# A change to a kernel

A Trainium2 kernel in Tile. Each change is traced through the code before it is run; then its result is given, and at the end why.

## The inputs

From the reference program:

~~~python
D_MODEL = 1024
BATCH = 1
SEQ = 2048
DEPTH = 1
HEAD_DIM = 64
A_Q_HEADS = 8
A_KV_HEADS = 2
A_WINDOW = 128
B_GROUPS = ((128, 1), (512, 4), (2048, 16))
B_HEADS_PER_GROUP = 8
A_WIDTH = A_Q_HEADS * HEAD_DIM
B_WIDTH = B_HEADS_PER_GROUP * HEAD_DIM
N_BRANCHES = 2
N_BUCKETS = 32
MAX_DISTANCE = 1024
REL_HEADS = A_Q_HEADS + len(B_GROUPS) * B_HEADS_PER_GROUP
PROJ_SIZES = (A_WIDTH, A_KV_HEADS * HEAD_DIM, A_KV_HEADS * HEAD_DIM,
              len(B_GROUPS) * B_WIDTH, len(B_GROUPS) * B_WIDTH, len(B_GROUPS) * B_WIDTH,
              A_WIDTH, B_WIDTH, N_BRANCHES * D_MODEL)
IN_WIDTH = sum(PROJ_SIZES)
EPS = 1e-6
NEG_INF = -1e30
kernel_name = "hybrid_gated_window_dilated_attention_block"
_drawn_inputs = setup_inputs
def setup_inputs(seed: int = 0) -> dict:
    key = jax.random.key(seed)
    ks = jax.random.split(key, 16)
    f32 = jnp.float32
    x = jax.random.normal(ks[0], (BATCH, SEQ, D_MODEL), f32)
    norm_gain = 1.0 + 0.02 * jax.random.normal(ks[1], (DEPTH, D_MODEL), f32)
    w_in = jax.random.normal(ks[2], (DEPTH, D_MODEL, IN_WIDTH), f32) * D_MODEL ** -0.5
    q_norm_a = 1.0 + 0.02 * jax.random.normal(ks[3], (DEPTH, HEAD_DIM), f32)
    k_norm_a = 1.0 + 0.02 * jax.random.normal(ks[4], (DEPTH, HEAD_DIM), f32)
    q_norm_b = 1.0 + 0.02 * jax.random.normal(ks[5], (DEPTH, HEAD_DIM), f32)
    k_norm_b = 1.0 + 0.02 * jax.random.normal(ks[6], (DEPTH, HEAD_DIM), f32)
    sink_a = 0.5 * jax.random.normal(ks[7], (DEPTH, A_Q_HEADS), f32)
    rel_bias = 0.5 * jax.random.normal(ks[8], (N_BUCKETS, REL_HEADS), f32)
    w_branch_a = jax.random.normal(ks[9], (DEPTH, A_WIDTH, D_MODEL), f32) * A_WIDTH ** -0.5
    w_branch_b = jax.random.normal(ks[10], (DEPTH, B_WIDTH, D_MODEL), f32) * B_WIDTH ** -0.5
    b_merge = 0.1 * jax.random.normal(ks[11], (DEPTH, N_BRANCHES, D_MODEL), f32)
    w_out = jax.random.normal(ks[12], (DEPTH, D_MODEL, D_MODEL), f32) * D_MODEL ** -0.5
    return {"x": x, "norm_gain": norm_gain, "w_in": w_in, "q_norm_a": q_norm_a,
            "k_norm_a": k_norm_a, "q_norm_b": q_norm_b, "k_norm_b": k_norm_b,
            "sink_a": sink_a, "rel_bias": rel_bias, "w_branch_a": w_branch_a,
            "w_branch_b": w_branch_b, "b_merge": b_merge, "w_out": w_out}
def setup_inputs(seed=0):
    import zlib
    import numpy as np
    out = dict(_drawn_inputs(seed))
    spreads = {}
    factors = {'norm_gain': 8.0,
     'q_norm_a': 8.0,
     'k_norm_a': 8.0,
     'q_norm_b': 8.0,
     'k_norm_b': 8.0,
     'sink_a': 8.0,
     'rel_bias': 3.027,
     'b_merge': 8.0}
    for name, (base, spread) in spreads.items():
        noise = np.random.default_rng([zlib.crc32(name.encode()), seed]).standard_normal(out[name].shape)
        drawn = base * np.exp(spread * noise) if base else spread * noise
        out[name] = jnp.asarray(drawn.astype(out[name].dtype))
    for name, factor in factors.items():
        out[name] = (out[name] * factor).astype(out[name].dtype)
    return out
~~~

## The kernel

This version passes the check below. Parts that the changes do not touch are left out, as marked.

~~~python
from contextlib import ExitStack
import heapq
import numpy as np
import concourse.bass as bass
import concourse.tile as tile
from concourse import mybir
from concourse.masks import make_identity
F32 = mybir.dt.float32
F16 = mybir.dt.float16
I32 = mybir.dt.int32
AF = mybir.ActivationFunctionType
OP = mybir.AluOpType
AX = mybir.AxisListType
PSUM = bass.MemoryType.PSUM
# ... lines 15 to 19 left out
HD = 64
# ... lines 21 to 35 left out
        us.append(("B", p, 2))
        us.append(("B", p, 0))
    return us
UNITS = unit_order()
NU = len(UNITS)
NPAIR = 8 * NU
V_ONES = 0.077
EVAC = (0.015, 0.025, 0.099)
NORM = (0.028, 0.136, 0.32, 0.626, 0.744, 0.904, 0.962, 1.033, 1.118)
LS = 2.887
LAGS = {'A': (-0.21, 0.002, 0.019, 0.144, 0.276, 0.337, 0.417), 'B': (-0.156, -0.001, 0.042, 0.169, 0.19, 0.379, 0.525)}
LV = {'A': 1.111, 'B': 1.829}
OUT = 0.007
B_LAST = 0.763
DRAIN = 0.8
A_MERGE = (0.085, 0.258, 0.51, 0.671, 1.503, 0.761)
B_MERGE = (-0.037, 0.133, 0.333, 0.507, 0.665, 1.053)
Y_PART = (-0.097, 0.483, 0.709, 0.893, 0.943)
GATE = (-0.123, -0.064, 0.329)
W_STEP = (0.1, 0.465, 1.9, 0.445, 4.197, 0.146, 0.342)
W_MAX = (3.762, 3.892)
G_PREP = (5.907, 6.882, 7.102, 7.671, 7.712, 7.812, 7.942)
N_PREP = (6.3, 7.15, 7.753)
B_GAP = (0.25, 0.138, 0.231)
Y_MAX = (0.026, 0.815, 0.839)
X_SQ = (5.098, 1.401, 9.779, 2.051)
X_CH = (9.3, 2.65, 1.024, 0.955, 1.155, 1.305)
X_ST = (1.3, 0.179)
X_G = (7.5, 15.282, 45.87)
X_GP = (2.1, 5.694, 7.094, 7.694, 8.894, 10.194)
X_W = (14.0, 38.0, 48.0, 1.1, 4.8, 5.2, 6.3, 0.6, 50.255)
X_WARM = (24, 16, 16, 16, 12)
X_TH = (0.8, 2.173, 3.5)
T_Y = (2.0, 0.8, 1.6, 1.5, 4.0, 26.0, 0.5, 1.3, 2.1, 1.6, 2.0)
T_P = ((0, 0.0, 0.03), (1, 3.0, 50.0), (2, 56.0, 75.0), (3, 82.0, 102.0), (4, 108.5, 128.3))
T_O = ((0, 62.0, 84.0), (1, 136.4, 154.0), (2, 136.9, 164.6), (3, 183.9, 190.0))
T_G = (143.4, 174.8, 176.0, 177.4)
T_S = (2.0, 11.0, 0.85, 1.6, 0.75, 1.5, 0.9, 1.3, 0.8)
T_H = (157.4, 2.0, 0.02)
T_GATE = (0.1, 0.1, 0.9, 1.0, 1.0)
T_W = (0.3, 5.5, 1.1, 8.5, 0.9, 14.0, 14.7, 16.2, 0.9, 0.8)
T_B = (20.0, 6.5, 1.55, 0.8)
T_BR = (7.0, 0.95, 20.0, 9.0, 34.0)
T_A = (0.3, 0.2, 1.5, 0.8, 1.2)
T_M = (16.0, 14.0, 2.0, 2.0, 1.0)
T_OUT = (0.1, 0.1, 1.431, 2.0)
# ... lines 82 to 88 stand in the diff
def block_kernel(tc, x, w_units, w_gate, w_mrg, w_brn, w_out, w_bra, gain, qkg, sink, bias_a, bias_b, b_merge, out):
    nc = tc.nc
    V = nc.vector
    A = nc.scalar
    G = nc.gpsimd
    T = nc.tensor
    es = ExitStack()
    cst = es.enter_context(tc.tile_pool(name="cst", bufs=1))
    xs = ExitStack()
    xp = xs.enter_context(tc.tile_pool(name="xp", bufs=1, side="right"))
    wp = es.enter_context(tc.tile_pool(name="wp", bufs=2))
    us = es.enter_context(tc.tile_pool(name="us", bufs=1))
    main = ExitStack()
    sm = main.enter_context(tc.tile_pool(name="sm", bufs=4))
    ubuf = us.tile([128, 192], F32, name="ubuf")
    ucount = [0]
    def ucol():
        ucount[0] += 1
        return ubuf[:, ucount[0] - 1:ucount[0]]
    dr = es.enter_context(tc.tile_pool(name="dr", bufs=1, space=DRAM))
    done = set()
    idf = cst.tile([128, 128], F32, name="idf")
    make_identity(nc, idf[:])
    ones = cst.tile([128, 128], F32, name="ones")
    V.memset(ones[:], 1.0)
    XH = xp.tile([128, NCH, SE], F16, name="XH")
    XL = xp.tile([128, NCH, SE], F16, name="XL")
    gn = cst.tile([128, NCH], F32, name="gn")
    def pow2(mx, name):
        m = sm.tile([128, 1], F32, name="pw_m")
        V.tensor_scalar(m[:], mx, 2.0 ** -14, None, OP.max)
        p = sm.tile([128, 1], F32, name="pw_p")
        V.tensor_scalar(p[:].bitcast(I32), m[:].bitcast(I32), 0x7F800000, None, OP.bitwise_and)
        r = sm.tile([128, 1], F32, name="pw_r")
        V.reciprocal(r[:], p[:])
        s = ucol()
        inv = ucol()
        V.tensor_scalar(s[:], r[:], 2.0 ** 14, None, OP.mult)
        V.tensor_scalar(inv[:], p[:], 2.0 ** -14, None, OP.mult)
        return s, inv
    wtiles = {}
    def raw_tile():
        return wp.tile([128, NCH, 384], F32, name="wraw", bufs=1)
    def w_load(u, parts=(0, 1, 2, 3)):
        if u not in wtiles:
            wtiles[u] = [raw_tile()]
# ... lines 135 to 138 left out
    def gains(raw, c0, n):
        v = raw[:, c0:c0 + 2, :n]
        G.tensor_tensor(v, v, gn[:, c0:c0 + 2].unsqueeze(2).to_broadcast([128, 2, n]), OP.mult)
    def w_gain(u, i):
        gains(wtiles[u][0], 2 * i, 384 if u < NU else 256)
    held = [False, True]
# ... lines 145 to 147 left out
        held[0] = held[1]
# ... lines 149 to 152 left out
        held[0] = False
# ... lines 154 to 172 left out
    def w_sum(u):
        ps = norm_sum(wtiles[u][3][:])
        if ps is None:
# ... lines 176 to 180 left out
        wtiles[u] = [raw, s, inv, wh, wl]
    def w_hi(u, i):
        n = 384 if u < NU else 256
        raw, s, inv, wh, wl = wtiles[u]
        c = slice(2 * i, 2 * i + 2)
        A.activation(wh[:, c, :n], raw[:, c, :n], AF.Copy, scale=s[:])
    def w_lo(u, i):
        n = 384 if u < NU else 256
        raw, s, inv, wh, wl = wtiles[u]
        c = slice(2 * i, 2 * i + 2)
        V.scalar_tensor_tensor(wl[:, c, :n], raw[:, c, :n], s[:], wh[:, c, :n], OP.mult, OP.subtract)
        if i == 3:
            done.add(("w", u))
    def w_scale(u):
        for i in range(4):
            w_gain(u, i)
            w_square(u, i)
        for f in (w_sum, w_pow):
            f(u)
    def w_split(u):
        for i in range(4):
            w_hi(u, i)
            w_lo(u, i)
    def rs_guess(a, n):
        y = sm.tile([128, 10], F32, name="rs_y")
        V.tensor_scalar(y[:, :n].bitcast(I32), a.bitcast(I32), -0.5, float(0x5F3759DF), OP.mult, OP.add)
        return y[:, :n]
    def rs_newton(a, yv, r, n, pool):
        t = sm.tile([128, 10], F32, name="rs_t")
        tv = t[:, :n]
        for i in range(3):
            if pool:
                G.tensor_tensor(tv, yv, yv, OP.mult)
                G.tensor_tensor(tv, tv, a, OP.mult)
                G.tensor_scalar(tv, tv, -0.5, 1.5, OP.mult, OP.add)
                G.tensor_tensor(r if i == 2 else yv, tv, yv, OP.mult)
                continue
            V.tensor_tensor(tv, yv, yv, OP.mult)
            V.scalar_tensor_tensor(tv, tv, -0.5, a, OP.mult, OP.mult)
            V.scalar_tensor_tensor(r if i == 2 else yv, tv, 1.5, yv, OP.add, OP.mult)
    zd = [dr.tile([2, S, 132], F32, name=f"zd{p}") for p in range(4)]
    ytd = [dr.tile([128, S], F32, name=f"ytd{c}") for c in range(8)]
    gtd = [dr.tile([128, S], F32, name=f"gtd{c}") for c in range(8)]
    mgd = {k: dr.tile([128, S], F32, name=f"mgd{k}") for k in range(16)}
    ymx = us.tile([128, 32], F32, name="ymx")
# ... lines 226 to 235 stand in the diff
        for f in tproj_list(ps, wh, wl, c0, q, nch, XHt, XLt, ch0):
            f()
    def tproj_list(ps, wh, wl, c0, q, nch=NCH, XHt=XH, XLt=XL, ch0=0):
        n = 3 * nch
        ts = slice(512 * q, 512 * q + 512)
        out = []
        for ch in range(ch0, ch0 + nch):
            for w, xx in ((wh, XHt), (wh, XLt), (wl, XHt)):
                i = len(out)
                out.append(lambda w=w, xx=xx, ch=ch, i=i: T.matmul(
                    ps[:], lhsT=w[:, ch, c0:c0 + 128], rhs=xx[:, ch, ts], start=(i == 0), stop=(i == n - 1)))
        return out
    gw = {}
    def g_load(c, raw=None, parts=(0, 1)):
        if raw is None:
            raw = sp0.tile([128, NCH, 128], F32, name="graw", bufs=2)[:]
        for i in parts:
            nc.sync.dma_start(out=raw[:, 4 * i:4 * i + 4, :], in_=w_gate[c][:, 4 * i:4 * i + 4, :])
        gw[c] = [raw]
    def g_gain(c, i):
        v = gw[c][0][:, 4 * i:4 * i + 4, :]
        G.tensor_tensor(v, v, gn[:, 4 * i:4 * i + 4].unsqueeze(2).to_broadcast([128, 4, 128]), OP.mult)
    def g_square(c):
        pool = gp if c > 1 else sp0
        bufs = 1 if c > 1 else 2
        gh = pool.tile([128, NCH, 128], F16, name="gh", bufs=bufs)
        gl = pool.tile([128, NCH, 128], F16, name="gl", bufs=bufs)
        sq = sm.tile([128, 1], F32, name="gsq")
        A.activation(gh[:], gw[c][0], AF.Square, accum_out=sq[:])
        gw[c] += [gh, gl, sq]
    def g_sum(c):
        ps = norm_sum(gw[c][3][:], 1)
        if ps is None:
            return False
        gw[c][3] = ps
    def g_pow(c):
        raw, gh, gl, ps = gw[c]
        s, inv = norm_pow(ps)
        ih = ucol()
        V.tensor_scalar(ih[:], inv[:], 0.5 / SX, None, OP.mult)
        gw[c] = (gh, gl, ih, raw, s)
    def g_hi(c):
        gh, gl, ih, raw, s = gw[c]
        A.activation(gh[:], raw, AF.Copy, scale=s[:])
    def g_lo(c):
# ... lines 281 to 287 left out
        ps = pj_p.tile([128, 512], F32, name="pj")
        return tproj_list(ps, gh, gl, 0, q), gate_steps(ps, c, q, ih, m)
    def gate_steps(ps, c, q, ih, m):
        th = []
        def tanh():
            th.append(gp.tile([128, 512], F32, name="yo", bufs=3))
            if m is None:
# ... lines 295 to 298 left out
        def gate():
            if m is None:
                V.scalar_tensor_tensor(th[0][:], th[0][:], 1.0, ps[:], OP.add, OP.mult)
        def store():
            d = gtd[c] if m is None else mgd[m]
# ... lines 304 to 307 left out
    def at(t, f, *args):
        seq[0] += 1
        heapq.heappush(heap, (t, seq[0], f, args))
    now = [0.0]
    def until(t):
        while heap and heap[0][0] <= t:
            now[0], _, f, args = heapq.heappop(heap)
            f(*args)
    def chain(steps):
        steps = sorted(steps, key=lambda e: e[0])
        done = [0]
        def go(k):
            if done[0] < k or steps[k][1](*steps[k][2:]) is False:
# ... lines 321 to 323 left out
        for k, e in enumerate(steps):
            at(e[0], go, k)
    st = ExitStack()
    sp0 = st.enter_context(tc.tile_pool(name="sp0", bufs=1))
# ... lines 328 to 363 left out
    def x_turn(t, h):
        xps[t, h] = ps = s_p.tile([128, 4, 128], F32, name="s")
# ... lines 366 to 390 left out
    def warm(n):
        ps = pv_p.tile([128, 512], F32, name="pv")
        v = ones[:].bitcast(F16)
        for _ in range(n):
# ... lines 395 to 425 left out
    for c in range(3):
# ... lines 427 to 429 left out
        chain([(b + X_GP[0] * i, g_gain, c, i) for i in range(2)]
              + [(b + d, f, c) for d, f in zip(X_GP[1:], (g_square, g_sum, g_pow, g_hi, g_lo))])
    at(X_W[0], w_load, 0)
    steps = [(X_W[2] + X_W[4], w_sum, 0), (X_W[2] + X_W[5], w_pow, 0)]
    for i in range(4):
        steps += [(X_W[1] + 1.9 * i, w_gain, 0, i), (X_W[2] + X_W[3] * i, w_square, 0, i),
                  (X_W[2] + X_W[6] + X_W[3] * i, w_hi, 0, i), (X_W[2] + X_W[6] + X_W[7] + X_W[3] * i, w_lo, 0, i)]
    chain(steps)
# ... lines 438 to 458 left out
    wk = main.enter_context(tc.tile_pool(name="wk", bufs=2, reuse_waits="tile"))
    bp = main.enter_context(tc.tile_pool(name="bp", bufs=1, reuse_waits="tile"))
    def xclass(X, g, r):
        return X[:].rearrange("p c (j d) -> p c d j", d=DIL[g])[:, :, r, :]
    class Unit:
        def __init__(self, u):
            self.kind, self.idx, self.g = UNITS[u]
# ... lines 466 to 468 left out
            if self.kind == "A":
# ... lines 470 to 475 left out
            self.br = 0 if self.kind == "A" else 1
            self.shift = self.kind == "B" and self.n > 1
            self.v, self.kq, self.kt, self.t = {}, {}, {}, {}
            if self.kind == "A" or self.g == 0:
                self.nm = us.tile([128, NT, self.nq], F32, name=f"nm{self.kind}", bufs=2)
# ... lines 481 to 490 left out
        def bias_load(self):
            big = self.u % 2 == 0
            b = bp.tile([128, 4, N_BIAS_A] if big else [128, 4, 128], F32, name=f"b{self.u % 2}")
            if self.kind == "A":
# ... lines 495 to 501 left out
    def drain(t):
        return min(t, NPAIR + 1 + DRAIN * (t - NPAIR - 1))
# ... lines 504 to 506 left out
    class Pair:
# ... lines 508 to 511 left out
        def matmuls(self, i):
            un, (r, c) = self.un, self.subsets[i]
            self.ps[i] = ps = pj_p.tile([128, 512], F32, name="pj")
            out = []
            h, lo = subset(0, un.g, r, c, not un.shift), subset(1, un.g, r, c, not un.shift)
            k = 0
            for ch in range(NCH):
                for lhs, rhs in ((h, un.wh), (h, un.wl), (lo, un.wh)):
# ... lines 520 to 523 left out
        def plan(self, e):
            for i in range(2):
                at(e[i] - V_ONES, self.v_ones, i)
                for d, f in zip(EVAC, (self.evac_qk, self.v_hi, self.v_lo)):
                    at(e[i] + d, f, i)
            steps = (self.square, self.stats, self.newton, self.scale, self.gain, self.hi, self.lo, self.swap, self.turn)
            for d, f in zip(NORM, steps):
                at(e[1] + d, f)
# ... lines 532 to 536 left out
        def v_ones(self, i):
# ... lines 538 to 540 left out
            else:
                vt = wk.tile([128, 2, 130], F16, name="vt", bufs=VT_BUFS)
# ... lines 543 to 555 left out
        def square(self):
            n = 2 * self.nh * HD
            w = self.nw = 4 if self.un.kind == "B" else 6
            sp = wk.tile([128, 2 * 2 * 6 * HD], F16, name="spl")
            self.sp = sp[:, :4 * w * HD].rearrange("p (a b c d) -> p a b c d", a=2, b=2, d=HD)
            self.sq = sp[:].bitcast(F32)
# ... lines 562 to 582 left out
        def hi(self):
            n = 2 * self.nh
            self.q = self.rw[:, :n * HD].rearrange("p (s h e) -> p s h e", s=2, e=HD)
            A.activation(self.sp[:, :, 0, :self.nh, :], self.q, AF.Copy)
        def lo(self):
            sp, nh = self.sp, self.nh
            V.tensor_tensor(sp[:, :, 1, :nh, :], self.q, sp[:, :, 0, :nh, :], OP.subtract)
        def swap(self):
            if self.nw > self.nh:
                for i in range(2):
                    G.tensor_copy(self.sp[:, i, :, 5, :], self.sp[:, i, :, 4, :])
        def turn(self):
            un, nw = self.un, self.nw
            def turned(out, i, rows=slice(0, 128)):
                nc.sync.dma_start_transpose(out=out, in_=self.sp[rows, i].rearrange("p a b c -> p (a b c)"))
            if not un.shift:
                t = wk.tile([128, 2048], F16, name="kq", bufs=KQ_BUFS)[:, :256 * nw].rearrange("p (a b) -> p a b", a=nw)
                for i, s in enumerate(self.subsets):
                    turned(t[:, :, 128 * i:128 * i + 128], i)
                    un.kq[s] = t, 128 * i
                return
            for i, (r, c) in enumerate(self.subsets):
                m, b = divmod(un.n * r + c, 4)
                if b == 0:
                    un.kt[m] = wk.tile([128, 2048], F16, name="kq", bufs=KQ_BUFS)[:].rearrange("p (a b) -> p a b", a=4)
                    if c == 0 and un.n > 4:
                        un.ke = wk.tile([128, 4, 128], F16, name="kqe", bufs=1)
                        turned(un.ke[:, :, 64:128], i, slice(0, 64))
                    else:
                        turned(un.kt[m if c == 0 else m - 1][:, :, 448:512], i, slice(0, 64))
                    turned(un.kt[m][:, :, 0:64], i, slice(64, 128))
                else:
                    turned(un.kt[m][:, :, 128 * b - 64:128 * b + 64], i)
                if c == un.n - 1 and un.n > 4:
                    turned(un.ke[:, :, 0:64], i, slice(64, 128))
    class Item:
        def __init__(self, un, r, i, h0):
            self.un, self.r, self.i, self.h0 = un, r, i, h0
            n = un.n
            self.p0 = 0
            if un.kind == "A":
                cs = [c for c in (i - 1, i, i + 1) if 0 <= c < n]
                self.W = 128 * len(cs)
                self.b0 = 128 * (cs[0] - i + 1)
            elif n == 1:
                cs = [0]
                self.W = 128
                self.b0 = 64
            else:
                cs = [i, (i + 1) % n]
                self.W = 256 if 0 < i < n - 1 else 192
                self.b0 = self.p0 = 0 if i else 64
            self.segs = [(r, c) for c in cs]
# ... lines 636 to 643 stand in the diff
                at(v - .05, self.z_load)
            at(v, self.values)
            at(v + OUT, self.out, v + OUT)
        def room(self):
            un, W, w = self.un, self.W, self.width
            pr = wk.tile([128, 768], F32, name="pr")
            self.pr = pr[:, :2 * w]
            self.pv = self.pr.rearrange("p (h w) -> p h w", h=2)
# ... lines 652 to 661 stand in the diff
                for i, (a, b) in enumerate(((0, 0), (0, 1), (1, 0))):
                    for j in range(2):
                        rows = slice(64 * j, 64 * j + 64)
                        T.matmul(self.sv[j][:, o:o + w], lhsT=q[0][rows, nb * a + (self.h0 + j) // 2, q[1]:q[1] + 128],
                                 rhs=kt[rows, nb * b + nb - 1, k0:k0 + w], start=(i == 0), stop=(i == 2))
                o += w
            assert o == self.W
        def operands(self):
            un, r, i, n = self.un, self.r, self.i, self.un.n
            if not un.shift:
                keys = []
                for s in self.segs:
                    t, o = un.kq[s]
                    if keys and keys[-1][0] is t:
                        keys[-1] = t, keys[-1][1], keys[-1][2] + 128
                    else:
                        keys.append((t, o, 128))
                return un.kq[r, i], keys
            m, b = divmod(n * r + i, 4)
            t = un.kt[m]
            q = (t, 128 * b) if i < 15 else (un.ke, 0)
            if b == 0:
                return q, ([(un.kt[m - 1], 448, 64)] if i else []) + [(t, 0, 192)]
            if b < 3:
                return q, [(t, 128 * b - 64, 256)]
            if i == 15:
                return q, [(t, 320, 128), (un.ke, 64, 64)]
            return q, [(t, 320, 192)] + ([(un.kt[m + 1], 0, 64)] if i < n - 1 else [])
        def stat(self, j):
            un = self.un
            if un.kind == "A" or un.g == 0:
                return un.nm[:, self.i, self.h0 + j:self.h0 + j + 1]
            return self.z[:, j, 65:66]
        def maxima(self):
            un, W = self.un, self.W
            if not (un.kind == "A" or un.g == 0):
                self.z = wk.tile([128, 2, 66], F32, name="z", bufs=6)
            for j in range(2):
                V.tensor_tensor_reduce(out=self.pv[:, j, self.p0:self.p0 + W], in0=self.sv[j],
                                       in1=un.bias[:, self.h0 + j, self.b0:self.b0 + W],
                                       scale=ISIG[un.br][:], scalar=3.0e38, op0=OP.add, op1=OP.min,
                                       accum_out=self.stat(j))
        def exps(self):
            for j in range(2):
                v = self.pv[:, j, self.p0:self.p0 + self.W]
                A.activation(v, v, AF.Exp, bias=self.stat(j), scale=-1.0)
        def hi(self):
            n = 2 * len(self.segs)
            self.sp = wk.tile([128, 1536], F16, name="p2", bufs=3)[:, :256 * n]
            A.activation(self.sp[:, :128 * n], self.pr, AF.Copy, scale=PSC)
        def lo(self):
            n = 2 * len(self.segs)
            V.scalar_tensor_tensor(self.sp[:, 128 * n:], self.pr, PSC, self.sp[:, :128 * n], OP.mult, OP.subtract)
        def turn(self):
            n = 2 * len(self.segs)
            pt = wk.tile([128, 1536], F16, name="pt16", bufs=PT_BUFS)[:, :256 * n]
            pt = pt.rearrange("p (a b) -> p a b", b=128)
            nc.sync.dma_start_transpose(out=pt, in_=self.sp)
            self.ph, self.pl = pt[:, :n, :], pt[:, n:, :]
        def values(self):
            un, n = self.un, len(self.segs)
            self.po = pv_p.tile([128, 2, 72], F32, name="pv")
            for j in range(2):
                vh = 0 if un.kind == "A" else j
                for k, (p, c0, w) in enumerate(((self.ph, 0, HD + 1), (self.ph, 66, HD), (self.pl, 0, HD + 1))):
                    for s, key in enumerate(self.segs):
                        T.matmul(self.po[:, j, :w], lhsT=p[:, n * j + s, :], rhs=un.v[key][:, vh, c0:c0 + w],
                                 start=(k == 0 and s == 0), stop=(k == 2 and s == n - 1))
        def z_load(self):
            un, q = self.un, self.i // 2
            assert all(("z", un.idx, g, r, i) in done for g in (1, 2) for r in range(DIL[g]) for i in range(16 // DIL[g]))
            un.t[q] = zz = wk.tile([128, 3, 2, 2, 66], F32, name="zz")
            for gg in range(2):
                nc.sync.dma_start(
                    out=zz[:, 1 + gg],
                    in_=zd[un.idx][gg, 256 * q:256 * q + 256, :].rearrange("(b p) (h f) -> p b h f", p=128, h=2))
        def out(self, T0):
            un = self.un
            if un.kind == "A":
                q, b = divmod(self.i, 4)
                if q not in un.t:
                    un.t[q] = wk.tile([128, 4, 4, 66], F32, name="zz")
                A.activation(un.t[q][:, b, self.h0:self.h0 + 2, 0:65], self.po[:, :, 0:65], AF.Copy)
                if b == 3 and self.h0 == 2:
                    a_merge(T0, un, un.t[q], q)
            elif un.g == 0:
                q, b = divmod(self.i, 2)
                A.activation(un.t[q][:, 0, b, :, 0:65], self.po[:, :, 0:65], AF.Copy)
                if b == 1:
                    b_merge_q(T0, un, un.t[q], q)
            else:
                A.activation(self.z[:, :, 0:65], self.po[:, :, 0:65], AF.Copy)
                at(T0 + .1, self.z_store)
        def z_store(self):
            un = self.un
            dst = zd[un.idx][un.g - 1].rearrange("(j d) f -> d j f", d=un.d)[
# ... lines 758 to 763 stand in the diff
        def load(self):
            assert ("gt", self.chunk, self.q) in done
            self.o = gp.tile([128, 512], F32, name="yo", bufs=3)
            nc.sync.dma_start(out=self.o[:], in_=gtd[self.chunk][:, 512 * self.q:512 * self.q + 512])
        def plan(self, t):
            steps = [(t + d, f) for d, f in zip(Y_PART, (self.load, self.turn, self.gate, self.top, self.store))]
            if self.q == 3:
                steps += [(t + Y_PART[3] + d, f) for d, f in zip(Y_MAX, (self.max1, self.max2, self.max3))]
            chain(steps)
        def turn(self):
            if held[0]:
                return False
            held[0] = True
            self.ps = pt_p.tile([128, 512], F32, name="pt")
            for b in range(4):
                T.transpose(self.ps[:, 128 * b:128 * b + 128], self.y[:, b, :], idf[:])
        def gate(self):
            held[0] = False
            V.scalar_tensor_tensor(self.o[:], self.ps[:], gw[self.chunk][2][:], self.o[:],
                                   OP.mult, OP.mult)
        def top(self):
            k = 4 * self.chunk + self.q
            V.tensor_reduce(ymx[:, k:k + 1], self.o[:], AX.X, OP.max, apply_absolute_value=True)
        def store(self):
            nc.sync.dma_start(out=ytd[self.chunk][:, 512 * self.q:512 * self.q + 512], in_=self.o[:])
        def max1(self):
            self.m = sm.tile([128, 1], F32, name="ym")
            V.tensor_reduce(self.m[:], ymx[:, 4 * self.chunk:4 * self.chunk + 4], AX.X, OP.max)
            V.tensor_tensor(self.m[:], self.m[:], self.m[:], OP.mult)
        def max2(self):
            ps = norm_sum(self.m[:], 1)
            if ps is None:
                return False
            self.m = ps
        def max3(self):
            ys[self.chunk], yi[self.chunk] = norm_pow(self.m)
    def a_merge(t, un, za, q):
        j = un.idx
        nm, den = un.nm[:, 4 * q:4 * q + 4, :], za[:, :, :, 64]
        sh = [128, 4, 4]
        n2, e1, e2 = (sm.tile(sh, F32, name=f"am_{k}", bufs=2) for k in "nef")
        sd = sm.tile(sh, F32, name="am_sd", bufs=2)
        def exponents():
            V.tensor_tensor(n2[:], nm, nsnk[:, 4 * j:4 * j + 4].unsqueeze(1).to_broadcast(sh), OP.min)
            V.tensor_tensor(e1[:], n2[:], nm, OP.subtract)
            V.tensor_tensor(e2[:], n2[:], snk[:, 4 * j:4 * j + 4].unsqueeze(1).to_broadcast(sh), OP.add)
        def exps():
# ... lines 811 to 817 left out
        def product(c):
# ... lines 819 to 821 left out
            YPart(2 * j + c, q, y[:].rearrange("p b h e -> p b (h e)")).plan(t + A_MERGE[3 + c] + A_MERGE[5])
        for d, f in zip(A_MERGE, (exponents, exps, factors)):
# ... lines 824 to 826 left out
    def b_merge_q(t, un, zz, q):
# ... lines 828 to 840 left out
        def exps():
# ... lines 842 to 853 left out
        def sums():
# ... lines 855 to 859 left out
            if q % 2:
                YPart(4 + j, q // 2, un.y).plan(t + B_MERGE[5] * (B_LAST if t > NPAIR + 1 else 1))
        for d, f in zip(B_MERGE, (collect, exponents, exps, factors, products, sums)):
# ... lines 863 to 871 left out
        nc.sync.dma_start(out=pre[u][1][:, c], in_=w_bra[k, :, c] if k < 4 else w_out[h, :, 4 * i + j, :])
    def piece_square(u, k, half):
        v = pre[u][1][:, 1024 * half:1024 * half + 1024]
        A.activation(v, v, AF.Square, accum_out=psq[:, 2 * k + half:2 * k + half + 1])
    scales = {}
    def piece_sum():
        scales[0] = norm_sum(psq[:], 16)
        return scales[0] is not None
    def piece_pow():
        for k in range(3):
            scales["abo"[k]] = norm_pow(scales[0][:, (0, 4, 8)[k]:(4, 8, 16)[k]])
    imh = ucol()
    def mg_step(q, k):
        ps = pj_p.tile([128, 512], F32, name="pj")
        assert ("w", NU) in done
        return tproj_list(ps, wtiles[NU][3], wtiles[NU][4], 128 * k, q), gate_steps(ps, None, q, imh, 2 * DCS[0] + k)
    ws, fill = {}, {}
    for u in range(NU + 1):
        t = 8 * u
        steps = [(t + W_STEP[0] + B_GAP[0] * i, w_load, u + 1, (i,)) for i in range(4)]
        for i in range(4):
            steps += [(t + W_STEP[2] - W_STEP[6] + W_STEP[3] * i, w_gain, u + 1, i),
                      (t + W_STEP[2] + W_STEP[3] * i, w_square, u + 1, i),
                      (t + W_STEP[4] + W_STEP[3] * i, w_hi, u + 1, i),
                      (t + W_STEP[4] + W_STEP[5] + W_STEP[3] * i, w_lo, u + 1, i)]
        chain(steps + [(t + d, f, u + 1) for d, f in zip(W_MAX, (w_sum, w_pow))])
    for c, u, slots in FILLS:
        for q, k in enumerate(slots):
            fill.setdefault(k, []).append((g_step, c, q))
        if c == 2:
            continue
        t = 8 * u
        at(t + G_PREP[0] - .01, window, u)
        for i in range(2):
            at(t + G_PREP[0] + B_GAP[1] * i, lambda u=u, c=c, i=i: g_load(c, pre[u][0], (i,)))
        chain([(t + G_PREP[1] + .1 * i, g_gain, c, i) for i in range(2)]
              + [(t + d, f, c) for d, f in zip(G_PREP[2:], (g_square, g_sum, g_pow, g_hi, g_lo))])
    for k in range(8):
        u = 3 + k
        t = 8 * u
        if all(w != u for _, w, _ in FILLS):
            at(t + G_PREP[0] - .01, window, u)
        for j in range(4):
            at(t + N_PREP[0] + B_GAP[2] * j, piece_load, u, k, j)
        for half in range(2):
            at(t + N_PREP[1 + half], piece_square, u, k, half)
# ... lines 918 to 924 stand in the diff
        steps = [(f, args) for f, *args in fill.pop(t, [])]
        if u < NU:
            if j == 0:
                un = Unit(u)
                at(t + .02, un.bias_load)
                at(t + .6, un.scales)
                at(t + .9, un.bias_scale)
            subs = [divmod(2 * j + i, un.n) for i in range(2)]
            pair = Pair(un, subs)
            e = [t + 3.9 / (7.8 + 5.2 * len(steps)), t + 7.8 / (7.8 + 5.2 * len(steps))]
# ... lines 935 to 945 stand in the diff
        streams += [(5.2 / (7.8 * (u < NU) + 5.2 * len(steps)), f, None, args) for f, args in steps]
        pos = t
        for share, f, i, args in streams:
            until(pos)
            if args is None:
                mm, after = f(i), ()
            else:
                mm, after = f(*args)
            for k, m in enumerate(mm):
                until(pos + share * k / len(mm))
                m()
            pos += share
            for k, a in enumerate(after):
                at(pos + GATE[k], a)
        until(t + .999)
        if t == NPAIR - 2:
            V.tensor_scalar(imh[:], wtiles[NU][2][:], 0.5 / SX, None, OP.mult)
        t += 1
    main.close()
    sm = es.enter_context(tc.tile_pool(name="sms", bufs=2))
    fin = ExitStack()
    ps_p = fin.enter_context(tc.tile_pool(name="fps", bufs=8, space=PSUM))
    held[1] = False
    norm_bank[0] = lambda: ps_p.tile([128, 512], F32, name="fps")
    wtp = fin.enter_context(tc.tile_pool(name="wt", bufs=1))
    wt = [wtp.tile([128, 7, 4, 512], F16, name=f"wt{k}") for k in range(2)]
    f1s = ExitStack()
    y0 = f1s.enter_context(tc.tile_pool(name="y0", bufs=1))
    yq = f1s.enter_context(tc.tile_pool(name="yq", bufs=4))
    f1 = ExitStack()
    fg = f1.enter_context(tc.tile_pool(name="f1", bufs=2))
    YS = {}
    (sa, ia), (sb, ib), (so, io) = (scales[k] for k in "abo")
    clock = [0.0]
    def job(us, mm):
        until(clock[0])
        for k, m in enumerate(mm):
            until(clock[0] + us * k / len(mm))
            m()
        clock[0] += us
        return clock[0]
    ygs, ypool = {}, [(fg, 6, "fg")]
    def y_load(c, q):
        ygs[c, q] = ypool[0][0].tile([128, 512], F32, name=ypool[0][2], bufs=ypool[0][1])[:]
        nc.sync.dma_start(out=ygs[c, q], in_=ytd[c][:, 512 * q:512 * q + 512])
    def y_hi(c, q):
# ... lines 992 to 995 left out
    def y_part(t, q, ahead, early=None, loaded=0):
        for c in range(8):
            d = T_Y[7] if q == 2 else T_Y[8] if q == 3 else T_Y[2]
            b = t + d * c
            if c >= loaded:
                at(max(t - (T_Y[3] if early is None else early), b - ahead * d) + .001 * c, y_load, c, q)
# ... lines 1002 to 1035 left out
    def split(hi, lo, v, scale):
        return (lambda: A.activation(hi, v, AF.Copy, scale=scale[:]),
                lambda: V.scalar_tensor_tensor(lo, v, scale[:], hi, OP.mult, OP.subtract))
# ... lines 1039 to 1047 left out
    def b_blocks(t0, j):
        b11, b12, b21, b22 = (bw["out", j][:, k, :] for k in range(4))
        sub = {0: (b11, b12, b11), 1: (b12, b22, b12), 3: (b22, b22, b11), 5: (b21, b21, b22)}
        for i, (b, v) in enumerate(((B11, b11), (B22, b22), (B21, b21), (T1, b11), (T3, b12), (T2, b22), (N4, b21))):
            hi, lo = split(wt[0][:, b, j, :], wt[1][:, b, j, :], v, so4)
            at(t0 + T_B[2] * i, hi)
            at(t0 + T_B[2] * i + T_B[3], lambda lo=lo, b=b: (lo(), done.add(("b", j, b))))
# ... lines 1055 to 1110 left out
    def x_sums(t, c):
# ... lines 1112 to 1115 left out
        def hi(v, i):
            A.activation(xsum(i, c)[0], v, AF.Copy, scale=0.25)
        def lo(v, i):
# ... lines 1119 to 1121 left out
        steps = ((whole, v1, c, 1024), (whole, v2, c + 4, 1024), (V.tensor_tensor, v2, v1, v2, OP.add), (hi, v2, 0),
                 (whole, v3, c, 0), (V.tensor_tensor, v1, v3, v1, OP.subtract), (lo, v2, 0), (hi, v1, 2),
                 (V.tensor_tensor, v3, v2, v3, OP.subtract), (hi, v3, 1), (whole, v4, c + 4, 0), (lo, v1, 2),
                 (V.tensor_tensor, v4, v4, v3, OP.subtract), (hi, v4, 3), (lo, v3, 1), (lo, v4, 3))
        for k, (f, *args) in enumerate(steps):
            at(t + T_S[2] * k, f, *args)
    tw = {}
    def w_sums(t, n):
        u = NU + 1 + n
        def begin():
# ... lines 1132 to 1134 left out
            t2 = [yq.tile([128, 512], F32, name="yq")[:].bitcast(F16).rearrange("p (b c d) -> p b c d", b=2, c=4) for _ in range(2)]
# ... lines 1136 to 1150 left out
    def gate_group(n):
# ... lines 1152 to 1188 left out
        steps = ((A11, B11, lambda ps: copy(a, ps, 1.0)), (A12, B21, two), (S1, T1, lambda ps: copy(b, ps, 16.0)),
# ... lines 1190 to 1193 left out
        for k, (x, bl, f) in enumerate(steps):
# ... lines 1195 to 1225 left out
    for n, q in ((0, 1), (0, 3), (group0, 2), (1, 1), (1, 3), (group0, 5), (gate_group(1), 7), (2, 1), (2, 3),
# ... lines 1227 to 1229 left out
        else:
            for _ in range(q):
# ... lines 1232 to 1235 left out
    f2b = f1s.enter_context(tc.tile_pool(name="f2b", bufs=2))
    rs = ExitStack()
    f2 = rs.enter_context(tc.tile_pool(name="f2", bufs=2, side="right"))
    yp = rs.enter_context(tc.tile_pool(name="yp", bufs=1, side="right"))
    rs2 = ExitStack()
    yp2 = rs2.enter_context(tc.tile_pool(name="yp2", bufs=1, side="right"))
    yp3 = rs2.enter_context(tc.tile_pool(name="yp3", bufs=1, side="right"))
# ... lines 1243 to 1246 left out
    def a_blocks(t0, ch, qp):
# ... lines 1248 to 1253 left out
        def put(b, v):
            mm = f2.tile([128, 4, 2, 128], F16, name="mm", bufs=4)
            hi, lo = split(mm[:, :, 0, :], mm[:, :, 1, :], v.rearrange("p (g t) -> p g t", g=4), inv_m)
            hi()
            yield
            lo()
# ... lines 1260 to 1262 left out
        after = {1: (a21, a11, a21, OP.subtract), 2: (t, t, a11, OP.subtract), 4: (a12, a12, t, OP.subtract)}
# ... lines 1264 to 1298 left out
    steps = [(0, 0), (1, 0), (2, 0), (0, 2), (1, 2), (3, 0), (2, 2), (3, 2)] + [(i, q) for p in (4, 6) for q in (0, 2) for i in (p, p + 1)]
    steps += [(i, q) for p in (0, 4) for q in (1, 3) for i in range(p, p + 4)]
    t = clock[0]
    for k in range(3):
        at(t + T_H[2] + T_Y[9] * k, gate_load, BCS[steps[k][0]], steps[k][1])
# ... lines 1304 to 1308 left out
    for k, (i, q) in enumerate(steps):
        e = branch_pair(i, BCS[i], q)
        if k + 3 < len(steps):
            at(e + T_GATE[3], gate_load, BCS[steps[k + 3][0]], steps[k + 3][1])
# ... lines 1313 to 1323 left out
        if k == 15:
            until(clock[0])
            rs2.close()
            mp_ = rs.enter_context(tc.tile_pool(name="mp", bufs=1, side="right"))
# ... lines 1328 to 1331 left out
    f3 = fin.enter_context(tc.tile_pool(name="f3", bufs=2))
# ... lines 1333 to 1347 left out
    def group(g):
# ... lines 1349 to 1382 left out
    for g in range(8):
# ... lines 1384 to 1387 left out
        group(g)
    until(1e9)
    order.close()
    rs.close()
    fin.close()
    es.close()
def _t5_bucket(rel):
    half, exact = 16, 8
    n = np.abs(rel)
    nf = np.maximum(n, exact).astype(np.float64)
    large = exact + (np.log(nf / exact) / np.log(1024 / exact) * (half - exact)).astype(np.int64)
    large = np.minimum(large, half - 1)
    return (rel > 0).astype(np.int64) * half + np.where(n < exact, n, large)
def _bias_index(width, half, stride):
    q = np.arange(128)[:, None]
    rel = np.arange(width)[None, :] - (width - 128) // 2 - q
    return np.where(np.abs(rel) <= half, _t5_bucket(rel * stride), 32)
def _unit_cols(kind, j, g):
    if kind == "A":
        return np.concatenate([np.arange(256 * j, 256 * j + 256), np.arange(512 + 64 * j, 576 + 64 * j),
                               np.arange(640 + 64 * j, 704 + 64 * j)])
    o = 512 * g + 128 * j
    return np.concatenate([np.arange(b + o, b + o + 128) for b in (768, 2304, 3840)])
def _rows(w):
    return w.reshape(-1, 128, w.shape[1]).transpose(1, 0, 2)
def _layout(x, norm_gain, w_in, q_norm_a, k_norm_a, q_norm_b, k_norm_b, sink_a, rel_bias,
            w_branch_a, w_branch_b, b_merge, w_out):
    w = w_in[0]
    w_units = np.stack([_rows(w[:, _unit_cols(*u)]) for u in UNITS])
    cols = [5376 + 128 * c for c in range(8)] + [6400 + 128 * c + 1024 * k for c in (6, 7) for k in range(2)]
    w_gate = np.stack([_rows(w[:, c:c + 128]) for c in cols])
    wb = np.concatenate([w_branch_a[0], w_branch_b[0]], axis=0)
    w_mrg = np.stack([
        _rows(np.concatenate([w[:, 6400 + 128 * c:6528 + 128 * c], w[:, 7424 + 128 * c:7552 + 128 * c]], axis=1))
        for c in DCS[:6]])
    w_brn = np.stack([_rows(np.concatenate([wb[:, 128 * c:128 * c + 128] for c in BCS[i:i + 3] or BCS[:1]], axis=1))
                      for i in (0, 3, 5)])
    w_bra = wb.reshape(4, 128, 2048)
    wo = np.stack([_rows(w_out[0][:, 512 * h:512 * h + 512]) for h in range(2)])
    tab = np.concatenate([rel_bias, np.full((1, rel_bias.shape[1]), -1e30, np.float32)], axis=0)
    ba = tab[_bias_index(N_BIAS_A, 128, 1)][:, :, :8]
    bias_a = ba.transpose(2, 0, 1).reshape(2, 4, 128, N_BIAS_A).transpose(0, 2, 1, 3)
    bias_b = np.stack([tab[_bias_index(N_BIAS_B, 64, DIL[g])][:, :, 8 + 8 * g:16 + 8 * g]
                       .transpose(2, 0, 1).reshape(4, 2, 128, N_BIAS_B).transpose(0, 2, 1, 3)
                       for g in range(3)], axis=1)
    qkg = np.stack([q_norm_a[0], k_norm_a[0], q_norm_b[0], k_norm_b[0]])[None]
    bm = b_merge[0].reshape(2, 8, 128).transpose(2, 0, 1).reshape(128, 16)
    return [x[0], w_units, w_gate, w_mrg, w_brn, wo, w_bra, norm_gain.reshape(NCH, 128).T, qkg, sink_a, bias_a, bias_b, bm]
_INS = ["x", "w_units", "w_gate", "w_mrg", "w_brn", "w_out", "w_bra", "gain", "qkg", "sink", "bias_a", "bias_b", "b_merge"]
# ... lines 1437 to 1443 stand in the diff
        arrays[f"in_{name}_dram"] = a
        args.append(nc.dram_tensor(f"in_{name}_dram", a.shape, mybir.dt.from_np(a.dtype), kind="ExternalInput").ap())
    args.append(nc.dram_tensor("out_0_dram", (S, D), F32, kind="ExternalOutput").ap())
    with tile.TileContext(nc, schedule_with_timeline_sim=True) as tc:
        block_kernel(tc, *args)
    r = _run(nc, [arrays], core_ids=[0])
    return r.results[0]["out_0_dram"].reshape(1, S, D)
~~~

## The check

Each version is built for the chip and then run in the instruction-level simulator with its race detector on. The run must end, and the outputs must be finite and agree with the reference within bounds. A version can fail by a data race, a semaphore race, a deadlock, NaN or inf, wrong values, a read of memory that it has not written, or a refusal by the build. The simulator fills memory that was never written with NaN and refuses most reads of bytes that still belong to an earlier tile. Tile gives a tile its slot at its first write; tiles of one tag take their slots in the order in which the code first writes them, while other ready work may be reordered; a deadlock over slots is found when the kernel is built.

## Change 1, to the kernel above

~~~diff
--- before.py
+++ after.py
@@ -82,7 +82,7 @@
 FILLS = ((2, None, (2, 2, 4, 5)), (3, 0, (8, 9, 10, 12)), (4, 1, (17, 18, 20, 21)), (5, 2, (24, 25, 26, 28)), (6, 3, (32, 35, 37, 38)), (7, 4, (40, 41, 42, 44)), (9, 6, (57, 59, 60, 61)), (10, 7, (64, 65, 66, 68)), (11, 10, (88, 89, 90, 92)), (8, 13, (116, 116, 118, 118)))
 XT_BUFS = 14
 KQ_BUFS = 3
-VT_BUFS = 10
+VT_BUFS = 12
 PT_BUFS = 4
 N_BIAS_A = 384
 N_BIAS_B = 256
@@ -226,10 +226,10 @@
     ys, yi = {}, {}
     gp = main.enter_context(tc.tile_pool(name="gp", bufs=1))
     pj_p = main.enter_context(tc.tile_pool(name="pj", bufs=2, space=PSUM))
-    s_p = main.enter_context(tc.tile_pool(name="sp", bufs=3, space=PSUM))
+    s_p = main.enter_context(tc.tile_pool(name="sp", bufs=4, space=PSUM))
     pt_p = main.enter_context(tc.tile_pool(name="pt", bufs=1, space=PSUM))
     norm_bank = [lambda: pt_p.tile([128, 512], F32, name="pt")]
-    pv_p = main.enter_context(tc.tile_pool(name="pv", bufs=2, space=PSUM))
+    pv_p = main.enter_context(tc.tile_pool(name="pv", bufs=1, space=PSUM))
     order = ExitStack()
     order.enter_context(tc.manual_schedule())
     def tproj(ps, wh, wl, c0, q, nch=NCH, XHt=XH, XLt=XL, ch0=0):
@@ -636,8 +636,8 @@
             self.width = 128 * len(cs)
         def plan(self, s):
             un = self.un
-            steps = (self.room, self.logits, self.maxima, self.exps, self.hi, self.lo, self.turn)
-            for d, f in zip(LAGS[un.kind], steps):
+            steps = (self.room, self.maxima, self.exps, self.hi, self.lo, self.turn)
+            for d, f in zip(LAGS[un.kind][:1] + LAGS[un.kind][2:], steps):
                 at(drain(s + d), f)
             v = drain(s + LV[un.kind])
             if un.kind == "B" and un.g == 0 and self.i % 2 == 0:
@@ -652,10 +652,10 @@
             if W < w:
                 z0 = 0 if self.p0 else W
                 G.memset(self.pv[:, :, z0:z0 + w - W], 0.0)
-        def logits(self):
+        def logits(self, banks, c0):
             un = self.un
             q, keys = self.operands()
-            self.sv = [s_p.tile([128, 512], F32, name="s")[:, :self.W] for _ in range(2)]
+            self.sv = [b[:, c0:c0 + self.W] for b in banks]
             nb = 3 if un.kind == "A" else 2
             o = 0
             for kt, k0, w in keys:
@@ -758,6 +758,13 @@
                 self.r, 128 * self.i:128 * self.i + 128, :]
             nc.sync.dma_start(out=dst, in_=self.z[:].rearrange("p h f -> p (h f)"))
             done.add(("z", un.idx, un.g, self.r, self.i))
+    def logits(items):
+        banks, c0 = None, 0
+        for it in items:
+            if banks is None or c0 + it.W > 512:
+                banks, c0 = [s_p.tile([128, 512], F32, name="s") for _ in range(2)], 0
+            it.logits(banks, c0)
+            c0 += it.W
     class YPart:
         def __init__(self, chunk, q, y):
             self.chunk, self.q, self.y = chunk, q, y
@@ -918,7 +925,7 @@
     chain([(98.0, piece_sum), (98.3, piece_pow)])
     for q in range(4):
         fill.setdefault(NPAIR + q, []).extend((mg_step, q, k) for k in range(2))
-    un, nxt = None, 0.0
+    un, nxt, held_items = None, 0.0, []
     t = 0
     while t < NPAIR or heap or any(k >= t for k in fill):
         u, j = divmod(t, 8)
@@ -935,11 +942,16 @@
             pair.plan(e)
             new = [(r, b) for r, c in subs for b in ([c - 1] if c else []) + ([c] if c == un.n - 1 else [])]
             items = [Item(un, r, b, h0) for r, b in new for h0 in ((0, 2) if un.kind == "A" else (0,))]
-            for it in items:
-                step = .25 if un.kind == "A" else .5
+            step = .25 if un.kind == "A" else .5
+            held_items += items
+            size = 2
+            while len(held_items) >= size:
+                group, held_items = held_items[:size], held_items[size:]
                 nxt = max(nxt, t + LS)
-                it.plan(nxt)
-                nxt += step
+                at(drain(nxt + LAGS[un.kind][1]), logits, group)
+                for it in group:
+                    it.plan(nxt)
+                    nxt += step
             streams = [(e[0] - t, pair.matmuls, 0, None), (e[1] - e[0], pair.matmuls, 1, None)]
         else:
             streams = []
@@ -1437,7 +1449,7 @@
 def kernel(**inputs):
     import concourse.bacc as _bacc
     from concourse.bass_utils import run_bass_kernel_spmd as _run
-    nc = _bacc.Bacc("TRN2", target_bir_lowering=False, num_devices=1)
+    nc = _bacc.Bacc("TRN2", target_bir_lowering=False, num_devices=1, dynamic_dma_scratch_size=1024)
     arrays, args = {}, []
     for name, a in zip(_INS, _layout(**{k: np.asarray(v) for k, v in inputs.items()})):
         a = np.ascontiguousarray(a)
~~~

### Trace

1. The diff, hunk by hunk.
   - `VT_BUFS` 10 to 12: tag `vt` in pool `wk`, 2 × 544 bytes per partition more.
   - `s_p` goes from 3 to 4 banks and `pv_p` from 2 to 1.
   - `plan` drops the per-item logits step and its lag.
   - `logits` takes `banks, c0` and slices `b[:, c0:c0 + self.W]`.
   - A new function `logits(items)` packs a group into pairs of `s` tiles.
   - The main loop gains `held_items`, groups of 2, and one `at(..., logits, group)` per group.
   - `dynamic_dma_scratch_size=1024` is passed to the builder.

2. PSUM total: pj 2 + s 4 + pt 1 + pv 1 = 8 banks, the same as 2+3+1+2. It fits exactly.

3. Do the lags still match their steps? `LAGS[:1] + LAGS[2:]` for A is (-0.21, 0.019, 0.144, 0.276, 0.337, 0.417) against room, maxima, exps, hi, lo, turn. Each step keeps its old lag. Logits run at nxt+0.002 (A) or nxt-0.001 (B), before the first maxima at +0.019 or +0.042, and `drain` keeps order. `self.sv` is set before each reader.

4. Can an item be left over, or grouped with another unit's item?
   - A gives 2, 4, ..., 4, 6 items: always even.
   - B with n=16: pair 0 gives item 0 (held); pair 1 gives 1 and 2, so group (0,1) goes and 2 is held; pair j sends (2j-2, 2j-1); pair 7 adds 13, 14, 15 and sends (12,13), (14,15).
   - n=4: 1 then 3 items, so (0,1), (2,3) at each odd pair.
   - n=1: 2 per pair.
   
   The list is empty at every unit's end, so `un.kind` is always the right one.

5. Packing. A middle items have W=384: 384+384 > 512, so each takes its own two banks, four in all. A edge items: 256+256=512, one pair. B: 192+256=448, 256+256=512, 128+128=256. No slice crosses 512 fp32, which is one 2 KiB bank.

6. Does `start` of the second item damage the first in the shared bank? The Trainium skill's PSUM page says `first_mm` clears the written bits of the bank in the written quadrants, not the data. Each segment's three matmuls finish before the next `start`, and segments use disjoint columns. Nothing accumulates across a clear.

7. Row tiles: rows 0–63 write `sv[0]` and rows 64–127 write `sv[1]`. The same page calls different row tiles in one bank a collision. `banks[0]` receives only j=0 and `banks[1]` only j=1, for both packed items, so each bank sees one row tile until its DVE readers release it. Item 1's maxima come after all the group's matmuls in the code, and the same-bank PE/DVE pair is ordered by tracked dependencies.

8. Slots of `s`. An A group takes 4 tiles; its second maxima is at nxt+0.269 and the next group's logits are at nxt+0.502. For B the second maxima is at +0.542, while the slots return for the group at +2. Every release precedes the reuse in program order.

9. `pv` with one buffer: `values` is at v and `out`, its only reader, at v+0.007. Within one unit the nearest next `values` is 0.25 later, 0.4 in the drain; where an A unit follows a B unit it is 0.032 later, still after `out`. `warm` writes its tile in one loop. Whether there are other x-phase uses, in lines left out, is not shown.

10. Keys: are both items' keys turned when the group runs at t+2.887? The newest subset's `turn` is at e[1]+1.118, at most t+2.118. Yes.

11. `kq`, 3 slots, now held longer. For n=16, `kt[m]` is last read by item 4m+4, in the group of pair 2m+3, at T+2m+5.886. `kt[m+3]` is first written no earlier than T+2m+6+0.43+1.118 = T+2m+7.55. For n=1, pair j's tile is read at j+3.886 (backlog 1.0) and reused at j+4.55 or later. For n=4: 4.886 against 7.55. At the n=16 end, `kt[3]` is read until T+10.886 and its slot returns after T+13. These close.

12. `vt`. For n=1 the items sit at t+3.887 and t+4.387, so values end at t+5.716 and t+6.216. Ten slots would return at about t+5.42: too early. Twelve return at t+6-0.077+e, at least 6.137 and 6.35 even with two fill steps. For n=16, subset 2j is read at j+5.716 and 2j+1 at j+6.216, with the same margins. Subset 0 is also read by item 15, beyond either rotation; the branch before `else: vt = ...` is left out, and the old timing already needed a separate home for it. That old timing for n=4 (values at t0+6.716) needs at least four such slots if they rotate per r; four return at about t0+8.1, after the new t0+7.216.

13. `z_load` asserts the z stores. Assuming a g=2 unit precedes, as the two `append` lines show, its last item is at T+3.387 and stores at T+5.323. Item 0 of g=0 is at T+3.887 and loads at T+5.666. The assert holds.

14. `pr`, `p2`, `pt16`, `z` and `zz` keep their item spacing of 0.25 or 0.5. `pt16` in B: written at s+0.525, read at s+1.829, fourth next at s+2.525.

15. `yo`, 3 slots, in the tail, with YPart shifted. With T=104 the loads fall at 112.179, 113.886, 115.486, 117.086 and the stores 1.04 later. Merge steps, if they share this tag, allocate near t+0.5 and t+0.98. After the load at 113.886, which `sums` pushes only at 113.983, the third following allocation is the one processed at about 115.5, and the store at 114.926 comes first. Ordered. For 115.486 the third is near 116.98, against a store at 116.526.

16. The `pt` flag: before the drain, B turns now hold it at fractions 0.759–0.985 of even slots; `w_sum` at 3.762 and `g_sum` at 7.671 are in odd ones. A held bank makes a chained step return False, not overwrite.

17. DMA scratch: SWDGE descriptors live there, and every printed DMA is issued from `nc.sync`, which is HWDGE and has no SBUF ring. The 1,088 bytes of `vt` growth are small beside a reserve cut from 16 KiB. Whether a left-out line issues a GpSimd DMA is not shown; the Trainium skill does not say how small the reserve may be.

18. Weighing. The riskiest new access is the packed write into an `s` bank; `c0 + it.W > 512` and the fixed `banks[j]` per row half close it. Slot lifetimes, the likeliest deadlock, all come out ordered, with `VT_BUFS = 12` matching the added delay. Remaining doubt sits in unseen users of `pv` and the scratch size. The forecast is a pass.

Verdict before the run: it passes the check (chance of passing: 77 in 100).

### Result

The version passed the check.

## Why change 1 passed

A near version deadlocked:

~~~text
DeadlockException: Deadlock detected!
Tile vt_5339 (needed by I-5340, InstMemset from kernel.py::543) is waiting for a slot of tag 'vt' (without tag= or offset=, a tile's tag is its name) of pool 'wk' (bufs=10); all of that tag's slots are held by vt_4448, vt_4540, vt_4639, vt_4722, vt_4779, vt_4834, vt_4987, vt_5034, vt_5193, vt_5283.
Tile pj_5438 (needed by I-5439, InstMatmult from kernel.py::245) is waiting for a slot of tag 'pj' (without tag= or offset=, a tile's tag is its name) of pool 'pj' (bufs=2); all of that tag's slots are held by pj_5289, pj_5351.
If the tiles on a line above must be live at the same time, raise bufs= for their tag or give some of them another tag.
[cut]
~~~

From that version to this one:

~~~diff
--- before.py
+++ after.py
@@ -83,5 +83,5 @@
 XT_BUFS = 14
 KQ_BUFS = 3
-VT_BUFS = 10
+VT_BUFS = 12
 PT_BUFS = 4
 N_BIAS_A = 384
~~~

The new grouping delays reads of `vt`. In a 16-block B unit, `while len(held_items) >= size` holds item 2j until pair j+1, so its `values` runs at j+5.716 and that of item 2j+1 at j+6.216. In a one-block unit with the carried backlog the same offsets hold. A pair normally takes two `vt` tiles. With ten slots pair j's first slot is wanted again by `v_ones` at j+5+0.5-0.077 = j+5.423, before the reads. Ungrouped, the last reads came at 5.216 and 5.716, ahead of 5.423 and 5.923 in slots without fill steps, which protected the passing kernel there.

`VT_BUFS = 12` moves the reuse to j+6.423, or j+6.137 and j+6.352 with two fill steps, past 5.716 and 6.216.

The near version differs only in that line. Its message has `vt_5339`, needed by an InstMemset, waiting with all ten slots held. The missing readers are likely later `values` matmuls; the message does not name them. `pj` waits too, likely as a consequence. The rule rests on the message, which shows a first write waiting while every slot of the tag is held, and on the check's text, which says that tiles of one tag are first written in code order; a slot returns only after its readers.

The trace in hindsight. The forecast was right. Step 12 decided it, naming both the ten-slot order in slots without fill steps (5.42 before 5.716) and the twelve-slot margin; both recount correctly. Step 11 says `kt[3]`'s slot "returns after T+13". That needs a four-block unit next, but the order is left out; with a unit that takes one `kq` tile per pair, the third comes as early as T+8+2+0.43+1.118 = T+11.55, still after T+10.886. Step 11 also leaves out A units. Step 12's separate home for the wrapped subsets and step 13's unit order rest on left-out lines; steps 9 and 17 leave unseen `pv` users and GpSimd DMAs open. The pass settles these for the check, not for the chip.

To carry over. When items are held back to be issued in groups, recompute the last read of every rotating tile that they use and compare it with the first write that reuses the slot, including the trips where fill steps pull that write earlier.
